# A change to a kernel

A Trainium2 kernel in raw Bass. Each change is traced through the code before it is run; then its result is given, and at the end why.

## The inputs

From the reference program:

~~~python
D_MODEL = 1024
BATCH = 1
SEQ = 1024
DEPTH = 1
DEC_BATCH = 8
DEC_SEQ = 1
PAST_LEN = 2048
PAGE_SIZE = 128
HEAD_DIM = 64
A_HEADS = 8
KV_HEADS = 2
GROUP = A_HEADS // KV_HEADS
CMP_STRIDE = 16
CMP_LEN = 2 * CMP_STRIDE
SEL_BLOCK = 64
N_SELECT = 16
WINDOW = 512
Q_BLOCK = 128
ATTN_SCALE = HEAD_DIM ** -0.5
B_HEADS = 8
B_DK = 128
B_DV = 64
HGRN_CHUNK = 32
D_FF = 4 * D_MODEL
DEEPNORM_ALPHA = (2.0 * DEPTH) ** 0.25
DEEPNORM_BETA = (8.0 * DEPTH) ** -0.25
LN_EPS = 1e-5
NEG = -1e30
FORCE = 1e6
Q_A = A_HEADS * HEAD_DIM
KV_A = 2 * KV_HEADS * HEAD_DIM
GATE_A = 3 * A_HEADS
Q_B = B_HEADS * B_DK
F_B = B_HEADS * B_DK
I_B = B_HEADS * B_DV
G_B = B_HEADS * B_DV
MERGE = 2 * D_MODEL
SPLITS = (Q_A, KV_A, KV_A, KV_A, GATE_A, Q_B, F_B, I_B, G_B, MERGE)
D_IN = Q_A + 3 * KV_A + GATE_A + Q_B + F_B + I_B + G_B + MERGE
kernel_name = 'nsa_hgrn2_deepnorm_hybrid_step'
~~~

The reference program's inputs, by name, type and shape:

~~~text
x_prompt: float32 [1, 1024, 1024]
x_sample: float32 [8, 1, 1024]
cache_cmp_kv: float32 [1, 160, 128, 2, 2, 64]
cache_sel_kv: float32 [1, 160, 128, 2, 2, 64]
cache_win_kv: float32 [1, 8, 512, 2, 2, 64]
state_hgrn: float32 [1, 8, 8, 128, 64]
page_table: int32 [8, 16]
w_in: float32 [1, 1024, 6424]
cmp_w: float32 [1, 2, 32, 64, 64]
cmp_pos: float32 [1, 2, 32, 64]
hgrn_lb_logits: float32 [2, 1024]
hgrn_norm_g: float32 [1, 64]
w_br_a: float32 [1, 512, 1024]
w_br_b: float32 [1, 512, 1024]
w_out: float32 [1, 1024, 1024]
ln1_g: float32 [1, 1024]
ln1_b: float32 [1, 1024]
w_up: float32 [1, 1024, 4096]
w_down: float32 [1, 4096, 1024]
ln2_g: float32 [1, 1024]
ln2_b: float32 [1, 1024]
~~~

## The kernel

This version passes the check below. Parts that the changes do not touch are left out, as marked.

~~~python
from contextlib import ExitStack
import numpy as np
import concourse.bass as bass
from concourse import mybir
F32 = mybir.dt.float32
F32R = mybir.dt.float32r
BF16 = mybir.dt.bfloat16
I32 = mybir.dt.int32
U32 = mybir.dt.uint32
ALU = mybir.AluOpType
ACT = mybir.ActivationFunctionType
AX = mybir.AxisListType
P = 128
# ... lines 14 to 17 left out
NB = 8
T = SEQ + NB
# ... lines 20 to 27 left out
WINDOW = 512
# ... lines 29 to 31 left out
HG = 8
DV = 64
CH = 32
# ... lines 35 to 40 left out
NROW = NB * 8
# ... lines 42 to 44 left out
def constants():
# ... lines 46 to 60 left out
    row = np.arange(NROW)
# ... lines 62 to 73 left out
    at, out = 0, []
# ... lines 75 to 84 left out
def block_order():
    p, row = np.arange(P), np.arange(NROW)
# ... lines 87 to 98 left out
    at, out = 0, []
# ... lines 100 to 114 left out
class Steps:
    def __init__(self, eng, sem):
        self.eng, self.sem, self.n = eng, sem, 0
    def __call__(self, ins):
        ins.then_inc(self.sem, 1)
        self.n += 1
        self.eng.wait_ge(self.sem, self.n)
def hybrid_step(nc, x_p, x_s, c_cmp, c_sel, c_win, state, table, w_in, cmp_w, cmp_pos, lb_logits, norm_g,
                w_br_a, w_br_b, w_out, ln1_g, ln1_b, w_up, w_down, ln2_g, ln2_b, consts, kpos, dbias, before_d,
                y_p, y_s_out, cmp_p, sel_p, win_p, hg_p, cmp_s, sel_s, win_s, hg_s):
    with ExitStack() as ctx:
# ... lines 126 to 131 left out
        K = sb("consts_sb", [P, NC_])
        def const(name, rows=P):
            at, n = CONSTS[name]
            return K[0:rows, at:at + n]
        ident = const("ident")
        at, n = CONSTS["cmpmask"]
# ... lines 138 to 154 left out
        PS = ctx.enter_context(nc.psum_tensor("PS", [P, 8, 512], F32))
        xh_kept = nc.dram_tensor("x_high_kept", [P, KD * T], F32).ap().rearrange("p (k t) -> p k t", k=KD)
        vd_kept = nc.dram_tensor("v_decode_kept", [NB, HG * DV], F32).ap()
# ... lines 158 to 161 left out
        def view(at, *dims, rows=P):
            n = int(np.prod(dims))
            assert at + n <= ARENA, (at, n)
            v = arena[0:rows, at:at + n]
            names = "abcd"[:len(dims)]
            if len(dims) > 1:
                v = v.rearrange(f"p ({' '.join(names)}) -> p {' '.join(names)}",
                                **{names[i]: dims[i] for i in range(1, len(dims))})
            return v
# ... lines 171 to 203 left out
        hG = view(o_kept + 3 * T, T, rows=24)
        posrow = arena[64:65, o_kept + 3 * T:o_kept + 3 * T + SEQ]
        cmpT = view(o_kept + 2 * T, 4, NCMP_P, rows=HD)
        cmpK = view(o_kept + 2 * T + 4 * NCMP_P, 4, NCMP_P, rows=HD)
# ... lines 208 to 232 left out
        u_ps, u_act = sem("unit_chunk_ready"), sem("unit_chunk_copied")
# ... lines 234 to 323 left out
        P_win = view(o, NWIN, rows=NROW); o += NWIN
        P_cmp = view(o, NCMP_S, rows=NROW); o += NCMP_S
        P_sel = view(o, NSEL, rows=NROW)
        o += NSEL
        cmpbias = view(o, NCMP_S, rows=NROW); o += NCMP_S
        kcd = view(o, NB, NCMP_S); o += NB * NCMP_S
        vcd = view(o, NB, P); o += NB * P
        g64 = view(o, 24, rows=NROW); o += 24
        grow = view(o, 4, rows=NROW); o += 4
        dsm = view(o, 32, rows=NROW); o += 32
        o += 5 * NBLK_S - 1
        pnew = view(o, 2, NB, rows=NROW); o += 16
        pnewT = view(o, 2, NROW, rows=NB); o += 128
        xt2 = view(o, 2, 2048)
        tmp1 = view(o + 4096, 2, 2, NCMP_S, rows=HD)
# ... lines 339 to 407 left out
        at, n = CONSTS["causal"][0], NB * DV
        sth = K[:, at:at + n].rearrange("p (b v) -> p b v", b=NB)
# ... lines 410 to 417 left out
        Ub = view(o, NCH, DV); o += NCH * DV
        Sb = view(o, NCH, DV); o += NCH * DV
# ... lines 420 to 423 left out
        whH_end = o
        vt = view(X_B - NQ * 512, NQ, 512)
        xa = rounded("x_high_a", aT_at, 0, 4, T)
        xb = rounded("x_high_b", arena_at, X_B, 4, T)
# ... lines 428 to 434 stand in the diff
        sqb = view(o, NQ, DV); o += NQ * DV
        dec = view(o, NCH); o += NCH
        hsm = view(o, 96); o += 96
        lbt = view(o, 6, HG); o += 6 * HG
        ngt = view(o, 1); o += 1
        dfk = view(o, 2, HG, NB); o += 2 * HG * NB
        qz = view(o, HG, NB, NB); o += HG * NB * NB
# ... lines 442 to 446 left out
        U_IB = NU_ATT
        def unit_f(h):
            return U_IB + 4 + 2 * h + h // 2
        def unit_q(h):
# ... lines 451 to 459 stand in the diff
        vt_ps, vt_dve = sem("v_turned"), sem("v_tokens_copied")
        hf, hl, hs, he, hk = (sem("forget_ready"), sem("log_done"), sem("cumulated"), sem("decay_exp_done"), sem("keys_ready"))
        w_ps, w_act, w_dve = sem("hgrn_products"), sem("hgrn_copied_act"), sem("hgrn_copied_dve")
        s_s, r_act, on_s = sem("states_done"), sem("rms_done"), sem("normed_out")
# ... lines 464 to 466 left out
        dg_ps, dg_dve, sd_pool = sem("decode_state_products"), sem("decode_out_steps"), sem("decode_state_steps")
        vd_out, vk_pool = sem("decode_v_stored"), sem("decode_kv_products")
# ... lines 469 to 544 left out
        NS = NG - 2
# ... lines 546 to 649 left out
        def _(sp):
# ... lines 651 to 759 left out
            sp.dma_start(lng[:, 0, :], ln1_g.to_broadcast([P, D])).then_inc(ln_in, 16)
            sp.dma_start(lng[:, 1, :], ln1_b.to_broadcast([P, D])).then_inc(ln_in, 16)
# ... lines 762 to 768 left out
            for g in range(NG):
# ... lines 770 to 775 left out
                if g == NS:
                    sp.dma_start(lng[:, 0, :], ln2_g.to_broadcast([P, D])).then_inc(ln2_in, 16)
                    sp.dma_start(lng[:, 1, :], ln2_b.to_broadcast([P, D])).then_inc(ln2_in, 16)
                    sp.wait_ge(dn_ps, product(NS, 0, 0))
                rows = w_down[0, 2 * P * g:2 * P * (g + 1), :]
# ... lines 781 to 783 left out
                else:
                    sp.dma_start(wdn[:, g % 2], rows.rearrange("(j p) c -> p j c", p=P)).then_inc(wd_in[g % 2], 16)
# ... lines 786 to 823 left out
        def unit_matmuls(pe, n):
# ... lines 825 to 827 left out
            if n == U_IB + 1:
                for tiles in (range(4), range(4, KD)):
                    if tiles[0]:
                        pe.wait_ge(xh_in, 48)
                    for ci, (c0, cn) in enumerate(CHUNKS):
                        if not tiles[0]:
                            pe.wait_ge(u_act, 3 * n + ci - 2)
# ... lines 835 to 840 left out
            for ci, (c0, cn) in enumerate(CHUNKS):
                x = 3 * n + ci
                if x >= 3:
                    pe.wait_ge(u_act, x - 2)
# ... lines 845 to 856 left out
        def _(pe):
# ... lines 858 to 897 left out
            def cmp_parts():
                pe.wait_ge(cw_in, 16 * 16)
                pe.wait_ge(u_act, 3 * 2)
# ... lines 901 to 920 left out
            def kv_turn(t):
                n = toks(t)
                if t == 0:
                    pe.wait_ge(cp_dve, 4)
                    pe.wait_ge(u_act, 3 * 7)
# ... lines 926 to 933 left out
                pe.transpose(PS[0:n, bank + 1, 256:280], hG[0:24, P * t:P * t + n], ident[0:24, 0:24]).then_inc(kt_ps, 1)
# ... lines 935 to 947 left out
            def scores(j):
# ... lines 949 to 956 left out
                if j < 3:
                    pe.wait_ge(u_act, 3 * (NU_ATT - 1) + j + 1)
# ... lines 959 to 1038 left out
            def turn_parts(n):
                pe.wait_ge(o_act, 2 * n + 1)
                for a in range(3):
                    mm = pe.transpose(PS[:, 6 + n % 2, P * a:P * (a + 1)], out_parts(n)[:, P * a:P * (a + 1)], ident)
                mm.then_inc(ot_ps, 1)
            def turn_sum(n):
                pe.wait_ge(os_dve, 2 * n + 2)
                pe.transpose(PS[:, 6 + n % 2, 3 * P:4 * P], out_sum(n), ident).then_inc(ot_ps, 1)
# ... lines 1047 to 1065 left out
            def window_turn(b):
# ... lines 1067 to 1070 left out
                for a in range(4):
                    mm = pe.transpose(PS[:, 4 + b % 2, P * a:P * (a + 1)], window_raw(b)[:, 256 * a:256 * a + P], ident)
# ... lines 1073 to 1091 left out
            def cmp_turn(n):
                pe.wait_ge(*page_loaded(n))
                for a, (c, par, q) in enumerate((c, par, q) for c in range(2) for par in range(2) for q in range(4)):
# ... lines 1095 to 1097 left out
                    mm = pe.transpose(PS[:, a // 4, P * (a % 4):P * (a % 4 + 1)], page_buffer(n)[:, at:at + P], ident)
# ... lines 1099 to 1115 left out
            def cmp_v_turn(b):
                pe.wait_ge(kv_d, b + 1)
                pe.transpose(PS[:, 4 + 2 * (b % 2), 256:384], vct[:, b % 2, :], ident).then_inc(vc_ps, 1)
# ... lines 1119 to 1125 left out
            def sel_turn(m, s):
# ... lines 1127 to 1135 left out
                for a in range(4):
                    at = 256 * (4 * s + a)
                    mm = pe.transpose(PS[:, 4 + s, P * a:P * (a + 1)], page_buffer(16 + m)[:, at:at + P], ident)
# ... lines 1139 to 1149 left out
            for m in range(16):
# ... lines 1151 to 1164 left out
                if m in (7, 8):
                    pe.wait_ge(rank_s, 1)
                    blocked = mask16[:, :, :, :].rearrange("p c j f -> p (c j f)")[:, 0:4 * (NBLK_S - 1)]
                    for s in range(2):
                        mm = pe.matmul(PS[NROW * s:NROW * (s + 1), 2 + (m - 7), :], spread16[:, :],
                                       blocked.unsqueeze(1).to_broadcast([P, 4, P]), start=False, stop=(m == 7),
                                       skip_group_check=True)
                    mm.then_inc(rk_ps, 1)
                if m == 10:
                    pe.wait_ge(pc_dve, 2)
                    pe.wait_ge(wp_dve, 2)
                    for a in range(4):
                        pe.transpose(PS[:, 6, NROW * a:NROW * (a + 1)], P_win[:, P * a:P * (a + 1)], ident[0:NROW, 0:NROW])
                    pe.transpose(PS[:, 6, 4 * NROW:5 * NROW], P_cmp, ident[0:NROW, 0:NROW])
                    pe.transpose(PS[0:NB, 7, 0:NROW], pnew[:, 1, :], ident[0:NROW, 0:NROW]).then_inc(tw_ps, 1)
            first_halves(pe)
            pe.wait_ge(tw_dve, 2)
            for a in range(16):
                if a % 8 == 0:
                    pe.wait_ge(sl_dve, a // 8 + 1)
                mm = pe.transpose(PS[:, 3 + a // 8, NROW * (a % 8):NROW * (a % 8 + 1)], P_sel[:, P * a:P * (a + 1)],
                                  ident[0:NROW, 0:NROW])
# ... lines 1187 to 1190 left out
            pe.transpose(PS[0:NB, 7, NROW:2 * NROW], pnew[:, 0, :], ident[0:NROW, 0:NROW]).then_inc(ts_ps, 1)
# ... lines 1192 to 1220 left out
            for ci, (c0, cn) in enumerate(CHUNKS):
                if ci == 2:
                    pe.wait_ge(pv8_dve, NB + 1)
                    for a in range(2):
                        mm = pe.transpose(PS[:, 7, P * a:P * (a + 1)], acc8[:, a, :], ident)
# ... lines 1226 to 1235 left out
            for t in range(NQ + 1):
# ... lines 1237 to 1239 left out
                pe.wait_ge(u_act, 3 * (U_IB + 4))
                for j in range(4):
                    mm = pe.transpose(PS[0:n, 5 + t % 3, P * j:P * (j + 1)], ibT[:, j, P * t:P * t + n], ident)
                mm.then_inc(vt_ps, 1)
            unit_matmuls(pe, unit_q(0))
# ... lines 1245 to 1250 left out
            def turn_out(h):
                pe.wait_ge(on_s, h + 1)
                for s in (9, 10):
                    bank = wbank(h, s)
                    for j in range(4):
                        mm = pe.transpose(PS[:, bank, P * j:P * (j + 1)], onb[:, 4 * (s - 9) + j, :], ident)
# ... lines 1257 to 1264 stand in the diff
                if t == 0:
                    pe.wait_ge(*copied(wstep(h, 3)))
                    wbank(h, 8)
                for j in range(4):
                    rows = slice(CH * j, CH * (j + 1))
                    pe.matmul(PS[rows, 3 + wstep(h, 8) % 5, DV * t:DV * (t + 1)], atm[rows, t, :], vt[rows, t, DV * h:DV * (h + 1)],
                              start=(t == 0), stop=False, skip_group_check=True)
            def out_states(h, t):
                if t == 0:
                    pe.wait_ge(s_s, NCH * (h + 1) - 1)
                for j in range(4):
                    c = 4 * t + j
                    if c:
                        mm = pe.matmul(PS[CH * j:CH * (j + 1), 3 + wstep(h, 8) % 5, DV * t:DV * (t + 1)],
# ... lines 1279 to 1282 left out
            def turn_decayed(h):
                pe.wait_ge(hk, h + 1)
                for s in (0, 1):
                    bank = wbank(h, s)
                    for j in range(4):
                        t = 4 * s + j
                        mm = pe.transpose(PS[:, bank, P * j:P * (j + 1)], lcb[:, P * t:P * (t + 1)], ident)
                    mm.then_inc(w_ps, 1)
            def unit_and_heads(n, h, turned=None):
                pe.wait_ge(w_in_s[n % WR], 32 * (n // WR + 1))
                pe.wait_ge(wl_dve, n + 1)
                for ci, (c0, cn) in enumerate(CHUNKS):
                    x = 3 * n + ci
                    pe.wait_ge(u_act, x - 2)
                    for k in range(KD):
                        mm = split_product(pe, unit_out(x, P, cn), [whH[:, n % 2, k, :]], [wl[:, n % WR, k, :]],
                                           [x_high(k)[:, c0:c0 + cn]], [xl[:, k, c0:c0 + cn]], start=(k == 0),
                                           stop=(k == KD - 1))
                        if k == KD - 1:
                            mm.then_inc(u_ps, 1)
                        if ci == 2 and k == 4 and h is not None:
                            for t in range(NQ):
                                out_inner(h, t)
                            for t in range(NQ):
                                out_states(h, t)
                        if ci == 2 and k == 4 and turned is not None:
                            turn_decayed(turned)
            for h in range(HG):
                if h and h % 2 == 0:
                    unit_and_heads(unit_f(h + 1), h - 1, h)
                elif h == 0:
                    unit_matmuls(pe, unit_f(1))
                    turn_decayed(0)
# ... lines 1316 to 1326 left out
                at = [wbank(h, 4 + j) for j in range(4)]
                for t in range(NQ):
                    for j in range(4):
                        rows = slice(CH * j, CH * (j + 1))
                        mm = pe.matmul(PS[:, at[j], DV * t:DV * (t + 1)], kkt[rows, t, :], vt[rows, t, DV * h:DV * (h + 1)],
                                       start=True, stop=True)
                        if t == NQ - 1:
                            mm.then_inc(w_ps, 1)
                if h + 1 < HG:
                    unit_matmuls(pe, unit_q(h + 1))
                if h and h % 2 == 0:
                    turn_out(h - 1)
                if h + 1 < HG:
                    pe.wait_ge(u_act, 3 * unit_q(h + 1) + 1)
                    state_out(h)
                if h % 2 == 0:
                    unit_and_heads(unit_g(h // 2), h, HG - 1 if h == HG - 2 else None)
            def merge_gate(s, ab, h=None):
                i, ci = s // 3, s % 3
                c0, cn = CHUNKS[ci]
                n = U_M + 3 * i + ab
                if ci == 0:
                    pe.wait_ge(wl_dve, gate_split(i, ab) + 1)
# ... lines 1350 to 1361 left out
            pe.wait_ge(u_act, 3 * U_M)
# ... lines 1363 to 1365 left out
            state_out(HG - 1)
            merge_gate(1, 0)
            pe.wait_ge(*copied(wstep(HG - 1, 6)))
            merge_gate(1, 1, HG - 1)
            pe.wait_ge(m_act, 2)
            pe.wait_ge(dg_dve, 4)
            merge_gate(2, 0)
# ... lines 1373 to 1379 stand in the diff
            pe.wait_ge(*copied(wstep(HG - 1, 7)))
            pe.wait_ge(*copied(wstep(HG - 1, 10)))
            for s in range(NM):
                i, ci = s // 3, s % 3
# ... lines 1384 to 1419 left out
            def turn_x1(p):
# ... lines 1421 to 1423 left out
                for half in range(2):
                    if p >= 2:
                        pe.wait_ge(x1l_dve, 2 * (p - 2) + half + 1)
                    for j in range(4):
                        k = 4 * half + j
                        mm = pe.transpose(PS[:, 4 + 2 * (p % 2) + half, P * j:P * j + n], x1[0:n, t, P * k:P * (k + 1)],
                                          ident[0:n, 0:n])
# ... lines 1431 to 1494 left out
            def down_decode(g):
                pe.wait_ge(wd_in[g % 2], 16 * (g // 2 + 1))
                pe.wait_ge(sqd_dve, 2 * (g + 1))
                for c in range(4):
                    j, half = c // 2, c % 2
                    rows = wd_raw[:, c, :] if g < NS else wdn[:, g % 2, j, 512 * half:512 * (half + 1)]
                    mm = pe.matmul(PS[32 * c:32 * c + NB, 4, :], ud[:, g % 2, j, :], rows,
                                   start=(g == 0), stop=(g == NG - 1), skip_group_check=True)
                mm.then_inc(dd_ps, 1)
            def down(g, p):
                pe.wait_ge(ul_dve, MIXED + 4 * g + p + 1)
                for m, (a, b, first) in enumerate(PRODUCTS):
# ... lines 1507 to 1511 left out
                    for i, (h, w) in enumerate(((hp_high[p][:, a - 1, :], wp_high[:, b, :]), (hp_high[p][:, a - 1, :], part_low(b)),
                                                (hp_low[p][:, a, :], wp_high[:, b, :]))):
                        mm = pe.matmul(PS[:, 5 + d % 3, :], h, w, start=(first and i == 0), stop=(i == 2), skip_group_check=True)
# ... lines 1515 to 1539 left out
        def _(act):
# ... lines 1541 to 1550 left out
            def unit_copy(n, chunks=range(3)):
                v, c, m, dst, fn = units[n]
                for ci in chunks:
                    c0, cn = CHUNKS[ci]
                    act.wait_ge(u_ps, 3 * n + ci + 1)
                    act.activation(dst[0:m, c0:c0 + cn], unit_out(3 * n + ci, m, cn), fn).then_inc(u_act, 1)
            def stage_q(n, parts=range(4)):
                cols = slice(512 * (n % 2), 512 * (n % 2 + 1))
                for p in parts:
# ... lines 1560 to 1564 left out
                    act.activation(dst, q, ACT.Copy, scale=HD ** -0.5).then_inc(q_s, 1)
# ... lines 1566 to 1568 left out
            for n in range(NU_ATT):
# ... lines 1570 to 1585 left out
                if n == 6:
                    act.wait_ge(cp_ps, 2)
                    act.wait_ge(u_act, 3 * 5)
# ... lines 1589 to 1593 left out
                if n == NU_ATT - 1:
# ... lines 1595 to 1597 left out
                    act.activation(small[:, 63:64], ident[:, 0:1], ACT.Exp)
                    act.wait_ge(ka_pool, 3)
                unit_copy(n)
            def exp(j):
# ... lines 1602 to 1609 left out
                if not wc:
                    n = P * (i + 1)
                    act.activation(probs(j, 0, n), sc[:, 0:n], ACT.Exp,
                                   bias=small[:, 16 * (j % 4):16 * (j % 4) + 1],
                                   accum_out=sums(j // 4)[:, 2 + two:3 + two]).then_inc(e_act, 1)
                else:
                    n = P * min(i + 1, 5)
                    for w, (c0, cn) in enumerate(((0, n), (n, NCMP_P))):
                        act.activation(probs(j, c0, cn), sc[:, c0:c0 + cn], ACT.Exp, bias=small[:, 16 * (j % 4) + w:16 * (j % 4) + w + 1],
# ... lines 1619 to 1667 left out
            for n in range(16):
                if n == 1:
                    act.wait_ge(ws_dve, 3)
                    act.activation(P_win, P_win, ACT.Exp, bias=dsm[:, 2:3], accum_out=dsm[:, 5:6]).then_inc(wx_act, 1)
# ... lines 1672 to 1681 left out
            for m in range(16):
# ... lines 1683 to 1692 left out
                if m == 2:
                    act.wait_ge(pc_max, 1)
                    act.activation(P_cmp, P_cmp, ACT.Exp, bias=dsm[:, 0:1], accum_out=dsm[:, 3:4]).then_inc(cm_act, 1)
            act.wait_ge(sm_dve, 1)
            act.activation(P_sel, P_sel, ACT.Exp, bias=dsm[:, 1:2], accum_out=dsm[:, 4:5]).then_inc(sl_act, 1)
# ... lines 1698 to 1702 left out
            for n in range(U_IB, unit_q(0) + 1):
# ... lines 1704 to 1724 left out
            def decay(h):
# ... lines 1726 to 1730 left out
                act.activation(lfb, lcb, ACT.Exp, scale=-1.0).then_inc(he, 1)
                act.wait_ge(he, 2 * h + 1)
                act.activation(lcb, lcb, ACT.Exp).then_inc(he, 1)
            def rms_factors(h):
                act.wait_ge(lb_s, h + 1)
                act.activation(hsm[:, 8:16], hsm[:, 0:8], ACT.Sqrt, scale=1.0 / DV, bias=hsm[:, 95:96]).then_inc(r_act, 1)
            decay(0)
            for h in range(HG):
# ... lines 1739 to 1755 left out
                if h + 1 < HG:
                    if h >= 1:
                        act.wait_ge(w_ps, wstep(h - 1, 8) + 1)
                    unit_copy(unit_q(h + 1))
                    if unit_q(h + 1) + 2 < U_M + 2:
                        split_high(act, unit_q(h + 1) + 2, whH[:, unit_q(h + 1) % 2])
# ... lines 1762 to 1774 left out
                act.wait_ge(g_ps, gate_done(s, ab))
                act.activation(gate_value(s, ab), PS[:, gate_bank(s, ab), 0:T // 3], ACT.Sigmoid).then_inc(m_act, 1)
            act.wait_ge(hk, HG)
            for ab in range(2):
# ... lines 1779 to 1785 stand in the diff
                sigmoid(2, ab)
            act.wait_ge(w_ps, wstep(HG - 1, 8) + 1)
            for ab in range(2):
                split_high(act, U_M + 3 + ab, whM[:, 2 + ab])
# ... lines 1790 to 1838 left out
            def deviation(p):
                n = toks(LN_ORDER[p])
                act.wait_ge(ln_v, p + 1)
                act.activation(rstd[0:n, 0:1], mv[0:n, 1:2], ACT.Sqrt, bias=epsb[0:n, :]).then_inc(ln_r, 1)
# ... lines 1843 to 1927 left out
            for p, t in enumerate(LN2_ORDER):
# ... lines 1929 to 1931 left out
                act.activation(rstd2[0:n, t, 0:1], mv2[0:n, t, 1:2], ACT.Sqrt, bias=epsb[0:n, :]).then_inc(ln_r, 1)
                if p < NQ:
                    act.activation(rstd2[0:n, t, 2:3], mv2[0:n, t, 0:1], ACT.Copy, scale=-1.0).then_inc(ln_r, 1)
                    act.wait_ge(ln_r, at + 2)
                    act.wait_ge(l2_f, p + 1)
                    act.activation(rstd2[0:n, t, 2:3], rstd2[0:n, t, 2:3], ACT.Copy, scale=rstd2[0:n, t, 1:2]).then_inc(ln_r, 1)
                    act.wait_ge(ln_r, at + 3)
                    act.activation(x1[0:n, t, gpsimd_columns(p)], x1[0:n, t, gpsimd_columns(p)], ACT.Identity,
                                   scale=rstd2[0:n, t, 1:2], bias=rstd2[0:n, t, 2:3]).then_inc(ln_r, 1)
                    if p in SHARED:
                        act.activation(shared_half(p), x1[:, t, 512:D], ACT.Identity, scale=rstd2[:, t, 1:2],
                                       bias=rstd2[:, t, 2:3]).then_inc(ln_r, 1)
        @block.vector
        def _(dve):
# ... lines 1946 to 1960 left out
            for half in range(2):
                dve.tensor_scalar(idx[:, half, :], PS[:, 7, 0:NB], 16.0, const("half")[:, half:half + 1],
                                  ALU.mult, ALU.add).then_inc(ix_s, 1)
            for n in range(4, 6):
                split_low(dve, n, n, whA[:, n % 2])
            cps = Steps(dve, cp_dve)
# ... lines 1967 to 1970 left out
            for c in range(2):
                s = slice(2 * c, 2 * c + 2)
                ins = dve.scalar_tensor_tensor(
                    out=cmpK[:, s, 0:NCMP_P - 1],
                    in0=PS[0:HD, 4:6, c * NCMP_P:(c + 1) * NCMP_P - 1],
                    scalar=cb[0:HD, c:c + 1], in1=cmpT[:, s, 1:NCMP_P], op0=ALU.add, op1=ALU.add)
# ... lines 1977 to 2028 left out
            def slope_row(n, parts=range(4)):
                cols = slice(512 * (n % 2), 512 * (n % 2 + 1))
                for p in parts:
                    two = p // 2
                    if p % 2 == 0:
                        if n >= 2 and p == 0:
                            dve.wait_ge(ss_ps, 16 * (n - 1))
                        dve.tensor_scalar(q2[two][64:65, cols], const("fresh")[64:65, cols], 0.0, 2.0 ** -(2 * (n // 2) + two + 1),
                                          ALU.mult, ALU.add).then_inc(q_row, 1)
# ... lines 2038 to 2067 left out
            def maxima(j):
# ... lines 2069 to 2081 left out
                dve.tensor_reduce(nm[:, 0:1], sc[:, 0:n], AX.X, ALU.max, negate=True).then_inc(m_dve, 1)
# ... lines 2083 to 2133 left out
            dve.tensor_reduce(dsm[:, 16:18], pnew, AX.X, ALU.add).then_inc(nw_dve, 1)
# ... lines 2135 to 2137 left out
            wn = Steps(dve, ws_dve)
# ... lines 2139 to 2142 left out
            wn(dve.tensor_tensor(P_win[:, 0:WINDOW], P_win[:, 0:WINDOW], PS[0:NROW, 6, :], ALU.add))
            dve.wait_ge(nw_dve, 1)
            wn(dve.tensor_copy(P_win[:, WINDOW:NWIN], dsm[:, 17:18]))
            wn(dve.tensor_reduce(dsm[:, 2:3], P_win, AX.X, ALU.max, negate=True))
            def window_probs():
                dve.wait_ge(wx_act, 1)
                ds(dve.reciprocal(dsm[:, 9:10], dsm[:, 5:6]))
# ... lines 2150 to 2153 left out
            def blocks_of(b):
# ... lines 2155 to 2157 left out
                for c in range(2):
                    for g in range(2):
                        dst = kcd[:, b, :] if c == 0 else vct[:, b % 2, :]
                        ins = dve.scalar_tensor_tensor(
                            out=dst[HD * g:HD * (g + 1), 0:NCMP_S - 1],
                            in0=PS[0:HD, 4 + 2 * (b % 2) + c, NCMP_S * g:NCMP_S * (g + 1) - 1],
                            scalar=cb[0:HD, c:c + 1], in1=tmp1[:, c, g, 1:NCMP_S], op0=ALU.add, op1=ALU.add)
# ... lines 2165 to 2183 left out
            def cmp_scores():
                dve.wait_ge(rk_ps, 1)
                dve.wait_ge(tb_in, 32)
                ds(dve.tensor_tensor(P_cmp, PS[0:NROW, 6, 0:NCMP_S], cmpbias, ALU.add))
                dve.tensor_reduce(dsm[:, 0:1], P_cmp, AX.X, ALU.max, negate=True).then_inc(pc_max, 1)
            def cmp_probs():
                dve.wait_ge(cm_act, 1)
                ds(dve.tensor_scalar(dsm[:, 6:7], dsm[:, 3:4], 1e-30, None, ALU.max))
                ds(dve.reciprocal(dsm[:, 7:8], dsm[:, 6:7]))
                dve.tensor_scalar(P_cmp, P_cmp, dsm[:, 7:8], None, ALU.mult).then_inc(pc_dve, 1)
            other = imp[:, 0:NBLK_S].unsqueeze(1).to_broadcast([P, RANK_J, NBLK_S])
            own_ = imp_own.unsqueeze(2).to_broadcast([P, RANK_J, NBLK_S])
            mine = ranking("mine")
            def importance():
# ... lines 2198 to 2200 left out
                ds(dve.tensor_reduce(imp_free[:, 0:NBLK_S - 1], PS[:, 7, 0:NCMP_S].rearrange("p (b r) -> p b r", r=4),
                                     AX.X, ALU.add))
                ds(dve.tensor_tensor(imp_free, imp_free, ranking("free"), ALU.mult))
                ds(dve.tensor_tensor(imp, imp_free, ranking("forced"), ALU.add))
            def ties():
                ds(dve.tensor_tensor(own_parts, imp.rearrange("p (c j) -> p j c", c=RANK_C),
                                     mine.unsqueeze(1).to_broadcast([P, RANK_J, RANK_C]), ALU.mult))
                ds(dve.tensor_reduce(imp_own, own_parts, AX.X, ALU.add))
                dve.tensor_tensor(rk1, other, own_, ALU.is_gt)
                ds(dve.tensor_tensor(rk2, other, own_, ALU.is_equal))
            def rank():
                ds(dve.tensor_tensor(rk2, rk2, ranking("before").rearrange("p (j b) -> p j b", j=RANK_J), ALU.mult))
                ds(dve.tensor_tensor(rk1, rk1, rk2, ALU.add))
                ds(dve.tensor_reduce(rank5, rk1, AX.X, ALU.add))
                ds(dve.tensor_scalar(mask5, rank5, N_SELECT - 0.5, NEG, ALU.is_gt, ALU.mult))
                for c in range(RANK_C):
                    ins = dve.tensor_scalar(mask16[:, c, :, :], mask5.unsqueeze(2).to_broadcast([P, RANK_J, 4]),
# ... lines 2218 to 2222 left out
            def add_scores(half):
# ... lines 2224 to 2226 left out
                for s in range(2):
                    cols = P_sel[:, 1024 * half + 512 * s:1024 * half + 512 * (s + 1)]
                    ins = dve.tensor_tensor(cols, cols, PS[NROW * s:NROW * (s + 1), 2 + half, :], ALU.add)
# ... lines 2230 to 2235 left out
            for m in range(16):
# ... lines 2237 to 2260 left out
                if m == 10:
                    ds(dve.tensor_reduce(dsm[:, 18:19], P_sel[:, 0:1024], AX.X, ALU.max, negate=True))
# ... lines 2263 to 2267 left out
            ds(dve.tensor_reduce(dsm[:, 19:20], P_sel[:, 1024:NSEL], AX.X, ALU.max, negate=True))
            dve.tensor_tensor(dsm[:, 1:2], dsm[:, 18:19], dsm[:, 19:20], ALU.min).then_inc(sm_dve, 1)
            dve.wait_ge(sl_act, 1)
            ds(dve.reciprocal(dsm[:, 8:9], dsm[:, 4:5]))
# ... lines 2272 to 2296 left out
            hv = Steps(dve, hd)
            split_low(dve, U_IB + 2, U_IB + 2, whH[:, U_IB % 2])
            dve.wait_ge(small_in, 64)
            hv(dve.tensor_tensor(lbt[:, 2, :], lbt[:, 0, :], lbt[:, 1, :], ALU.max))
            hv(dve.tensor_tensor(lbt[:, 3, :], lbt[:, 0, :], lbt[:, 2, :], ALU.subtract))
            hv(dve.tensor_tensor(lbt[:, 4, :], lbt[:, 1, :], lbt[:, 2, :], ALU.subtract))
            split_low(dve, U_IB + 3, U_IB + 3, whH[:, (U_IB + 3) % 2])
            dve.wait_ge(lb_act, 2)
            hv(dve.tensor_tensor(lbt[:, 5, :], lbt[:, 3, :], lbt[:, 4, :], ALU.add))
            hv(dve.reciprocal(lbt[:, 2, :], lbt[:, 5, :]))
            hv(dve.tensor_tensor(lbt[:, 0, :], lbt[:, 3, :], lbt[:, 2, :], ALU.mult))
            hv(dve.tensor_scalar(lbt[:, 1, :], lbt[:, 0, :], -1.0, 1.0, ALU.mult, ALU.add))
            hv(dve.memset(atm, 0.0))
            hv(dve.memset(qz, 0.0))
            hv(dve.memset(hsm[:, 95:96], LN_EPS))
            for n in range(U_IB + 4, unit_q(0) + 1):
                split_low(dve, n, n, whH[:, n % 2])
            for t in range(NQ + 1):
                n = toks(t)
                dve.wait_ge(vt_ps, t + 1)
                dve.tensor_copy(vt[:, t, :] if t < NQ else vdec, PS[0:n, 5 + t % 3, :]).then_inc(vt_dve, 1)
            split_low(dve, unit_f(1), unit_f(1), whH[:, unit_f(1) % 2])
            maskb = const("hgmask").bitcast(U32)
            def turned_out(h):
                dve.wait_ge(u_act, 3 * (unit_g(h // 2) + 1))
                hv(dve.tensor_copy(gbd[:, h // 2, :], gb[:, SEQ:T]))
# ... lines 2323 to 2329 left out
            def prepare(h):
                par = h % 2
                dve.wait_ge(u_act, 3 * (unit_f(h) + 1))
                dve.tensor_scalar(fT[:, par, :], fT[:, par, :], lbt[:, 1, h:h + 1], lbt[:, 0, h:h + 1], ALU.mult, ALU.add
# ... lines 2334 to 2337 left out
                hv(dve.tensor_scalar(kf, fT[:, par, :], -1.0, 1.0, ALU.mult, ALU.add))
                hv(dve.tensor_copy(dfk[:, 0, h, :], fT[:, par, SEQ:T]))
                hv(dve.tensor_copy(dfk[:, 1, h, :], kf[:, SEQ:T]))
                dve.wait_ge(hl, h + 1)
                dve.tensor_tensor_scan(lcb, const("fresh"), lfb, 0.0, ALU.mult, ALU.add).then_inc(hs, 1)
                dve.wait_ge(he, 2 * h + 2)
                dve.wait_ge(u_act, 3 * (unit_q(h) + 1))
                hv(dve.tensor_copy(qz[:, h, :, :].rearrange("p a b -> p (a b)")[:, 0:NB * NB:NB + 1], qT[:, par, SEQ:T]))
                hv(dve.tensor_tensor(qT[:, par, 0:SEQ], qT[:, par, 0:SEQ], lcb, ALU.mult))
                hv(dve.tensor_copy(dec, lcb[:, CH - 1:SEQ:CH]))
                hv(dve.tensor_tensor(kf[:, 0:SEQ], kf[:, 0:SEQ], lfb, ALU.mult))
                dve.tensor_tensor(lcb.rearrange("p (c i) -> p c i", c=NCH), kf[:, 0:SEQ].rearrange("p (c i) -> p c i", c=NCH),
                                  dec.unsqueeze(2).to_broadcast([P, NCH, CH]), ALU.mult).then_inc(hk, 1)
                dve.wait_ge(hk, h + 1)
            def out_squares(h):
# ... lines 2353 to 2356 left out
                hv(dve.tensor_tensor(sqb, osb, osb, ALU.mult))
                dve.tensor_reduce(hsm[:, 0:8], sqb, AX.X, ALU.add).then_inc(lb_s, 1)
            def out_normed(h, factors):
                dve.wait_ge(r_act, factors)
                hv(dve.reciprocal(hsm[:, 16:24], hsm[:, 8:16]))
                if h % 2 == 0 and h >= 2:
                    dve.wait_ge(w_ps, wstep(h - 1, 10) + 1)
# ... lines 2364 to 2369 stand in the diff
                    split_low(dve, unit_q(h + 1), unit_q(h + 1), whH[:, unit_q(h + 1) % 2])
                if h and h % 2 == 0:
                    out_squares(h - 1)
                for s in (2, 3):
                    i = wstep(h, s)
                    dve.wait_ge(w_ps, i + 1)
                    dve.copy_predicated(atm[:, 4 * (s - 2):4 * (s - 1), :].rearrange("p t c -> p (t c)"), maskb,
                                        PS[:, 3 + i % 5, 0:P]).then_inc(w_dve, 1)
                n = unit_q(h + 1) + 1 if h + 1 < HG else U_M
                for n1 in range(n, n + (1 if n < U_M else 2)):
# ... lines 2380 to 2385 stand in the diff
                        if h >= 1:
                            dve.wait_ge(hg_out, 16 * h)
                    if c == 0:
                        ins = dve.tensor_copy(Sb[:, 0, :], Ub[:, 0, :])
                    else:
                        ins = dve.scalar_tensor_tensor(out=Sb[:, c, :], in0=Sb[:, c - 1, :], scalar=dec[:, c:c + 1],
                                                       in1=Ub[:, c, :], op0=ALU.mult, op1=ALU.add)
                    ins.then_inc(s_s, 1)
                    dve.wait_ge(s_s, NCH * h + c + 1)
                if h and h % 2 == 0:
                    turned_out(h - 1)
                if h + 1 < HG:
                    prepare(h + 1)
                    if h % 2 == 0 and n + 1 < U_M:
# ... lines 2400 to 2417 stand in the diff
            for j in range(4):
                ins = dve.scalar_tensor_tensor(out=rT[:, j, SEQ:T], in0=PS[:, 2, 480 + NB * j:480 + NB * (j + 1)],
                                               scalar=ngt[:, 0:1], in1=gbd[:, j, :], op0=ALU.mult, op1=ALU.mult)
            dve.drain().then_inc(ph, 1)
# ... lines 2422 to 2428 left out
            ms = Steps(dve, me_s)
# ... lines 2430 to 2436 left out
            def branches_whole(ci):
                dve.wait_ge(g_ps, products_done(3 * SPLIT_UNITS[-1] + 2))
                for x in range(4):
                    dve.tensor_tensor(part_of((aM, rT), x, ci), part_of((am_low, rt_low), x, ci).bitcast(F32),
                                      part_high(x, ci).bitcast(F32), ALU.add).then_inc(am_whole, 1)
# ... lines 2442 to 2449 left out
            for s in range(NM):
# ... lines 2451 to 2472 left out
                dve.tensor_tensor(mT[:, i, c0:c0 + cn], gate_value(s, 0), gate_value(s, 1), ALU.add).then_inc(m_dve2, 1)
# ... lines 2474 to 2476 left out
            lc = Steps(dve, ln_c)
            def norm(p, done):
# ... lines 2479 to 2487 left out
                lc(dve.reciprocal(rstd[0:n, 1:2], rstd[0:n, 0:1]))
                dve.scalar_tensor_tensor(out=y, in0=y, scalar=rstd[0:n, 1:2], in1=lng[0:n, 1, :], op0=ALU.mult, op1=ALU.add
# ... lines 2490 to 2504 left out
            for p, t in enumerate(LN_ORDER):
# ... lines 2506 to 2510 left out
                if t < NQ:
                    dve.scalar_tensor_tensor(out=x1[:, t, :], in0=xr[:, p % 2, :], scalar=ALPHA,
                                             in1=PS[:, 2 * (p % 2):2 * (p % 2) + 2, :].rearrange("p a n -> p (a n)"),
                                             op0=ALU.mult, op1=ALU.add).then_inc(f_dve, 1)
                else:
                    for half in range(2):
                        lc(dve.scalar_tensor_tensor(out=x1[0:NB, NQ, 512 * half:512 * (half + 1)],
                                                    in0=xr[0:NB, p % 2, 512 * half:512 * (half + 1)], scalar=ALPHA,
                                                    in1=PS[32 * half:32 * half + NB, 2 * (p % 2), :], op0=ALU.mult, op1=ALU.add))
                    for half in range(2):
                        y = x1[0:NB, NQ, 512 * half:512 * (half + 1)]
                        lc(dve.tensor_tensor(y, y, PS[64 + 32 * half:64 + 32 * half + NB, 2 * (p % 2), :], ALU.add))
                    y = x1[0:NB, NQ, 512:D]
                    dve.tensor_tensor(y, y, PS[0:NB, 2 * (p % 2) + 1, :], ALU.add).then_inc(f_dve, 1)
# ... lines 2525 to 2537 left out
            def add_decode(bank):
                for half in range(2):
                    y = x1[0:NB, NQ, 512 * half:512 * (half + 1)]
                    lc(dve.tensor_tensor(y, y, PS[64 + 32 * half:64 + 32 * half + NB, bank, :], ALU.add))
# ... lines 2542 to 2582 left out
            def reciprocal(p):
                t = LN2_ORDER[p]
                n = toks(t)
                dve.wait_ge(ln_r, norm_start(p) + 1)
                return dve.reciprocal(rstd2[0:n, t, 1:2], rstd2[0:n, t, 0:1])
            def scale_shared(p):
                dve.wait_ge(ln_r, norm_start(p) + 5)
                lc(dve.tensor_tensor(shared_half(p), shared_half(p), lng[:, 0, 512:D], ALU.mult))
                dve.tensor_tensor(x1[:, LN2_ORDER[p], 512:D], shared_half(p), lng[:, 1, 512:D], ALU.add).then_inc(y_s, 1)
            def add_down(d, t, half, earlier):
# ... lines 2593 to 2596 left out
                dve.tensor_tensor(y, y, PS[:, 5 + d % 3, :], ALU.add).then_inc(dn_dve, 1)
            def add_product(g, p, m):
# ... lines 2599 to 2606 left out
                if m == 6:
                    y = x1[:, t, :].rearrange("p (h n) -> p h n", h=2)
                    ins = dve.tensor_tensor(y, y, sums.unsqueeze(1).to_broadcast([P, 2, 512]), ALU.add)
                else:
                    y = x1[:, t, 512 * half:512 * (half + 1)]
                    ins = dve.tensor_tensor(y, y, sums, ALU.subtract if m == 4 else ALU.add)
# ... lines 2613 to 2686 left out
            for e, (t, gs) in enumerate(LAST):
# ... lines 2688 to 2706 left out
                if p < NQ:
                    reciprocal(p).then_inc(l2_f, 1)
# ... lines 2709 to 2715 left out
            for half in range(2):
                y = x1[:, NQ - 1, 512 * half:512 * (half + 1)]
                dve.scalar_tensor_tensor(out=y, in0=y, scalar=rstd2[:, NQ - 1, 1:2], in1=lng[:, 1, 512 * half:512 * (half + 1)],
                                         op0=ALU.mult, op1=ALU.add).then_inc(y_s, 1)
        @block.gpsimd
        def _(pool):
            def store(t):
                rows = slice(P * t, P * (t + 1))
# ... lines 2724 to 2728 left out
                if t >= NQ // 2:
                    rows = slice(P * t - WINDOW, P * (t + 1) - WINDOW)
# ... lines 2731 to 2758 left out
            def load_page(n):
# ... lines 2760 to 2762 left out
                if n == 0:
                    pool.wait_ge(kept_out, 16)
                    pool.wait_ge(u_act, 3 * NU_ATT)
# ... lines 2766 to 2803 left out
            def load_state(h):
                pool.dma_start(sth, state[0, :, h].rearrange("b k v -> k b v")).then_inc(st_in, 16)
                for half in range(2):
                    rows = vd_kept[4 * half:4 * (half + 1), DV * h:DV * (h + 1)].unsqueeze(0).to_broadcast([P, 4, DV])
                    pool.dma_start(vdh[half], rows).then_inc(st_in, 16)
            pool.wait_ge(vt_dve, NQ + 1)
            pool.dma_start(vd_kept, vdec).then_inc(vd_out, 16)
            pool.wait_ge(vd_out, 16)
            load_state(0)
            for h in range(HG):
# ... lines 2814 to 2818 left out
                pool.tensor_tensor(sth, sth, dfk[:, 0, h, :].unsqueeze(2).to_broadcast([P, NB, DV]), ALU.mult).then_inc(sd_pool, 1)
                pool.wait_ge(vk_pool, 2 * (h + 1))
                pool.wait_ge(sd_pool, 3 * h + 1)
                for half in range(2):
                    s = sth[:, 4 * half:4 * (half + 1), :]
                    pool.tensor_tensor(s, s, vdh[half], ALU.add).then_inc(sd_pool, 1)
# ... lines 2825 to 2827 left out
                pool.dma_start(hg_s[0, :, h].rearrange("b k v -> k b v"), sth).then_inc(hgs_out, 16)
                if h + 1 < HG:
                    pool.wait_ge(hgs_out, 16 * (h + 1))
                    pool.wait_ge(dg_ps, h + 1)
# ... lines 2832 to 2834 left out
            def hidden_sums(g, p):
# ... lines 2836 to 2838 left out
                pool.tensor_tensor(h[:, 4, :], h[:, 0, :], h[:, 2, :], ALU.add).then_inc(l2_g, 1)
# ... lines 2840 to 2848 left out
            for p, t in enumerate(LN2_ORDER[:NQ]):
# ... lines 2850 to 2854 left out
                pool.tensor_tensor(y, y, lng[0:toks(t), 1, cols], ALU.add).then_inc(y_g, 1)
# ... lines 2856 to 2877 left out
~~~

## The check

Each version is built for the chip and then run in the instruction-level simulator with its race detector on. The run must end, and the outputs must be finite and agree with the reference within bounds. A version can fail by a data race, a semaphore race, a deadlock, NaN or inf, wrong values, a read of memory that it has not written, or a refusal by the build. The simulator fills memory that was never written with NaN and refuses most reads of bytes that still belong to an earlier tile.

## Change 1, to the kernel above

~~~diff
--- before.py
+++ after.py
@@ -428,7 +428,8 @@
         xb_first = rounded("x_high_b_first", arena_at, FIRST_XB, 4, T)
         wh_first = rounded("w_high_first", arena_at, FIRST_WH, KD, P)
         o = X_B + 4 * T
-        vdec = view(o, 512, rows=NB); o += 512
+        vdec = view(o, 512, rows=NB)
+        vspread = view(o, 512); o += 512
         gbd = view(o, 4, NB); o += 4 * NB
         onb = view(o, NQ, P); o += NQ * P
         osb = view(o, NQ, DV); o += NQ * DV
@@ -451,9 +452,9 @@
             return unit_f(h) + 1
         def unit_g(pair):
             return unit_q(2 * pair + 1) + 1
-        def decode_out(h, n=1):
-            at, row = T // 3 + DV * (h % 2), 32 * (h // 2)
-            return PS[row:row + NB, 0, at:at + DV * n]
+        def decode_out(group, h, n=1):
+            at = T // 3 + DV * (h % 2)
+            return PS[32 * group:32 * group + 2, 0, at:at + DV * n]
         def x_high(k):
             return xa[:, k, :] if k < 4 else xb[:, k - 4, :]
         small_in = sem("hgrn_small_loaded")
@@ -1257,8 +1258,11 @@
                     mm.then_inc(w_ps, 1)
             def state_out(h):
                 pe.wait_ge(sd_pool, 3 * (h + 1))
+                if h >= 2 and h % 2 == 0:
+                    pe.wait_ge(dg_dve, h // 2)
                 for b in range(NB):
-                    mm = pe.matmul(decode_out(h), qz[:, h, b, :], sth[:, b, :], start=(b == 0), stop=(b == NB - 1),
+                    first = b - b // 4
+                    mm = pe.matmul(decode_out(b % 4, h), qz[:, h, b, first:first + 2], sth[:, b, :], start=(b < 4), stop=(b >= 4),
                                    skip_group_check=True)
                 mm.then_inc(dg_ps, 1)
             def out_inner(h, t):
@@ -1373,7 +1377,8 @@
             pe.wait_ge(m_act, 3)
             pe.wait_ge(dg_dve, 8)
             for j in range(4):
-                mm = pe.transpose(PS[:, 2, 480 + NB * j:480 + NB * (j + 1)], vdec[:, P * j:P * (j + 1)], ident[0:NB, 0:NB])
+                mm = pe.matmul(PS[:, 2, 480 + NB * j:480 + NB * (j + 1)], vspread[:, P * j:P * (j + 1)],
+                               ident.rearrange("p (a r) -> p r a", a=4)[:, 0:2, :], start=True, stop=True)
             mm.then_inc(dg_ps, 1)
             merge_gate(2, 1)
             turn_out(HG - 1)
@@ -1779,7 +1784,7 @@
                 sigmoid(0, ab)
             sigmoid(1, 0)
             act.wait_ge(dg_dve, 6)
-            act.activation(hsm[0:NB, 32:40], hsm[0:NB, 24:32], ACT.Sqrt, scale=1.0 / DV, bias=hsm[0:NB, 95:96]).then_inc(r_act, 1)
+            act.activation(hsm[:, 32:40], hsm[:, 24:32], ACT.Sqrt, scale=1.0 / DV, bias=hsm[:, 95:96]).then_inc(r_act, 1)
             rms_factors(HG - 1)
             sigmoid(1, 1)
             for ab in range(2):
@@ -2364,6 +2369,15 @@
                 dve.tensor_tensor(onb[:, :, DV * (h % 2):DV * (h % 2 + 1)], osb,
                                   hsm[:, 16:24].unsqueeze(2).to_broadcast([P, NQ, DV]), ALU.mult).then_inc(on_s, 1)
                 dve.wait_ge(on_s, h + 1)
+            dv = Steps(dve, dg_dve)
+            def decode_pair(p):
+                if p == 0:
+                    dve.wait_ge(vd_out, 16)
+                    hv(dve.memset(vspread, 0.0))
+                dve.wait_ge(dg_ps, 2 * p + 2)
+                for j in range(4):
+                    ins = dve.tensor_copy(vspread[32 * j:32 * j + 2, 2 * DV * p:2 * DV * (p + 1)], decode_out(j, 2 * p, 2))
+                dv(ins)
             prepare(0)
             for h in range(HG):
                 if h + 1 < HG:
@@ -2380,6 +2394,8 @@
                     split_low(dve, n1, n1, whH[:, n1 % 2])
                 if h:
                     out_normed(h - 1, h)
+                if h and h % 2 == 0:
+                    decode_pair(h // 2 - 1)
                 for c in range(NCH):
                     if c == 0:
                         dve.wait_ge(*copied(wstep(h, 7)))
@@ -2400,18 +2416,14 @@
                         split_low(dve, n + 1, n + 1, whH[:, (n + 1) % 2])
                 if h % 2 == 0:
                     out_squares(h)
-            dv = Steps(dve, dg_dve)
-            dve.wait_ge(dg_ps, HG)
-            for h in range(0, HG, 2):
-                dv(dve.tensor_copy(vdec[:, DV * h:DV * (h + 2)], decode_out(h, 2)))
-            dv(dve.tensor_tensor(sqb[0:NB], vdec.rearrange("p (h v) -> p h v", h=HG), vdec.rearrange("p (h v) -> p h v", h=HG),
-                                 ALU.mult))
-            dv(dve.tensor_reduce(hsm[0:NB, 24:32], sqb[0:NB], AX.X, ALU.add))
+            decode_pair(HG // 2 - 1)
+            by_head = vspread.rearrange("p (h v) -> p h v", h=HG)
+            dv(dve.tensor_tensor(sqb, by_head, by_head, ALU.mult))
+            dv(dve.tensor_reduce(hsm[:, 24:32], sqb, AX.X, ALU.add))
             out_squares(HG - 1)
             dve.wait_ge(r_act, HG)
-            dv(dve.reciprocal(hsm[0:NB, 40:48], hsm[0:NB, 32:40]))
-            dv(dve.tensor_tensor(vdec.rearrange("p (h v) -> p h v", h=HG), vdec.rearrange("p (h v) -> p h v", h=HG),
-                                 hsm[0:NB, 40:48].unsqueeze(2).to_broadcast([NB, HG, DV]), ALU.mult))
+            dv(dve.reciprocal(hsm[:, 40:48], hsm[:, 32:40]))
+            dv(dve.tensor_tensor(by_head, by_head, hsm[:, 40:48].unsqueeze(2).to_broadcast([P, HG, DV]), ALU.mult))
             out_normed(HG - 1, HG + 1)
             turned_out(HG - 1)
             dve.wait_ge(dg_ps, HG + 1)
~~~

### Trace

1. Hunks in order.
 - `vspread` is a 128-row view over the 512 columns of `vdec`; the offset still grows by 512.
 - `decode_out(group, h, n)` now names PSUM bank 0, rows 32*group to 32*group+1, columns from T//3 + 64*(h%2).
 - `state_out` gains a wait on `dg_dve` at even h >= 2, and uses two-column windows of `qz` spread over four quadrants.
 - The final four PE transposes into bank 2 become matmuls of `vspread` with a rearranged `ident`.
 - The ACT square root takes all rows of `hsm`.
 - DVE gains `decode_pair`, called in the head loop at h = 2, 4, 6 and once after it.
 - The old tail copies of `vdec` go; square, reduce, reciprocal and scale act on 128 rows.

2. View bytes. `vdec` is stored by `pool.dma_start(vd_kept, vdec).then_inc(vd_out, 16)`. The first `decode_pair` does `dve.wait_ge(vd_out, 16)` and then `hv(dve.memset(vspread, 0.0))`, so the store has read the rows before they are cleared, and every row is written before the full-height square. `gbd` still starts 512 columns on. No space is added.

3. Does the window pick the right q? `qz[:, h, a, b]` is nonzero only on the diagonal, since the copy has stride NB+1 after a memset. `first = b - b // 4`: b=0 gives columns 0,1; b=3 gives 3,4; b=4 gives 3,4; b=7 gives 6,7. For b<4 the live column is row 0; for b>=4 it is row 1. Group j therefore holds batch j in row 0 and batch j+4 in row 1, each other term being zero. The values are right.

4. Accumulation flags. b=0..3 each have `start=True`, one per quadrant 0..3; b=4..7 accumulate into the same two rows and 64 columns. The Trainium skill's PSUM page says a first matmul clears bits over the bank in the quadrants written and leaves data alone. Head 1 therefore clears head 0's bits but keeps its columns 344..407, while writing 408..471. Unit products reuse bank 0 up to column 343, also without touching them. Each unit accumulation group is closed before `state_out` runs in the printed order. This closes on data.

5. Overwrite of a pair. `state_out(2)` rewrites columns 344..407 and waits `dg_dve` >= 1, raised by `dv(ins)` in `decode_pair(0)`. `state_out(4)` waits 2, `state_out(6)` waits 3. The increment rides on the fourth copy, and VectorE is strict FIFO, so the four reads precede it.

6. Does that wait deadlock? DVE at h=2 reaches `decode_pair(0)` after `w_ps` steps 2 and 3 of head 2, `out_normed(1, 2)` and `dg_ps >= 2`. `dg_ps` = 2 comes from `state_out(1)` in PE iteration 1. PE issues steps 2, 3 and head 1's outputs earlier in iteration 2 than `state_out(2)`. `turn_out(1)` waits `on_s` 2, given by `out_normed` before the pair. No cycle appears in the printed lines.

7. The moved read itself. `decode_pair(0)` reads PS rows 0-1, 32-33, 64-65, 96-97 of bank 0 while the head loop is still running; formerly the reads came after `dg_ps >= HG`. Which other engine uses bank 0 then? `unit_out` is left out, but several printed lines fix it: units wait `u_act, x - 2`, a rotation of three chunks; the work banks are `3 + i % 5`; the decode columns start at T//3 = 344, just past one chunk; and `state_out(h)` is preceded by `pe.wait_ge(u_act, 3 * unit_q(h + 1) + 1)`, that is, by the copying out of chunk 0. Chunk ci of a unit thus lies in bank ci, and chunk 0 in bank 0, with 128 output rows covering all four quadrants.

8. Trip h=2 on PE: `unit_and_heads(unit_f(3), 1, 2)`, the score steps, the four `wbank(2, 4..7)` products, then `unit_matmuls(pe, unit_q(3))`. Chunk 0 has x = 3*unit_q(3) and writes bank 0. Its printed wait is `u_act >= x - 2`, the previous unit's chunk 0 copied by ACT. Its low weights come from `split_low(dve, unit_q(h + 1), ...)`, which stands earlier in DVE's iteration 2 than `decode_pair(0)`. The only `dg_dve` wait added is inside `state_out(2)`, issued after this unit. The two-column reads may therefore fall while the matmul streams into bank 0.

9. Does anything else hold PE back until the reads end? DVE's order in iteration 2 is: split, `out_squares(1)`, two `copy_predicated`, split of the next unit, `out_normed(1, 2)`, `decode_pair(0)`, then the `Sb` scan. PE's products need `vt`, `kkt` and free work banks; the DVE copies of steps 2 and 3 finish before the pair. `turn_out(1)` waits `on_s`, but it stands after `unit_matmuls(pe, unit_q(3))`. Lines 827 and 1316 to 1326 are left out; none of the printed waits names `dg_dve`. In the other direction, DVE waits on `dg_ps` 2 and on `w_ps` (2,3), and neither waits for `unit_q(3)` to finish. The pair of accesses is unordered both ways.

10. ACT too: `unit_copy(unit_q(3))` reads bank 0 chunk 0, gated by `u_ps` and `w_ps`, with no tie to the DVE read. The columns are disjoint, but the Trainium skill's PSUM page says two engines on one bank and quadrant collide even at disjoint columns, reads against reads included. In the tail the old order kept this apart: `pe.wait_ge(dg_dve, 4)` precedes `merge_gate(2, 0)`. Trips h=4 and h=6 repeat the fault with `unit_q(5)` and `unit_q(7)`.

11. Remaining counts. Four pair steps give `dg_dve` 4; square 5, reduce 6, reciprocal 7, scale 8. The waits for 4, 6 and 8 still match. Rows with no data give a square root of LN_EPS, read from `hsm[:, 95:96]`, set on all rows, so the reciprocal is finite.

12. Final matmul. `ident.rearrange("p (a r) -> p r a", a=4)[:, 0:2, :]` orders columns as r*4+a and selects partition 32a+r, batch a+4r. Eight columns come out in batch order, into bank 2 columns 480+8j, up to 511. Both operands are SBUF and fully written. This is legal and correct.

13. Weighing: arithmetic, counts and liveness hold. The fault met first is the early DVE read of bank 0 in `decode_pair(0)`, which nothing orders against the PE write of chunk 0 of `unit_q(3)` or ACT's copy of it. The forecast is a PSUM bank conflict, reported as a data race; the remaining doubt is the unseen `unit_out` and the omitted waits.

Verdict before the run: it fails with a data race (chance of passing: 14 in 100).

### Result

The version failed with a data race.

~~~text
PsumBankConflict: PSUM bank conflict (core 0): DVE READ(PS) and the earlier PE WRITE(PS) both use PSUM bank 0, partitions 0-31, and nothing orders them: the earlier instruction is PE instruction #5092 and engine DVE is only synchronized with PE instructions through #5036.
Prior Instruction I-6826 :  PE Matmult out=[dt.float32@PS_set:[[4096, 128], [1, 344]]] in=[dt.float32r@x_high_b_69_set+3096:[[4128, 128], [1, 344]], dt.float32r@w_low_52_set+3968:[[4096, 128], [1, 128]]] start_tensor_calc=False stop_tensor_calc=True tile_size=(128, 128) tile_position=(0, 0)  update:S[unit_chunk_ready]++1
Current Instruction I-19817 : DVE TensorCopy wait:S[decode_state_products]>=2 out=[dt.float32@arena_set+28848:[[32328, 2], [1, 128]]] in=[dt.float32@PS_set+344:[[4096, 2], [1, 128]]] 
~~~

## Trying a fix

Steps 7 to 9 found this fault: the DVE copy is `decode_pair(0)`, waiting for `dg_ps` 2. PE #5092, 344 columns wide, fits chunk 0 of `unit_q(3)`; DVE knows PE only through #5036. The read needs a place where bank 0 is ordered on both sides.

~~~diff
--- before.py
+++ after.py
@@ -1314,4 +1314,5 @@
             for h in range(HG):
                 if h and h % 2 == 0:
+                    pe.wait_ge(dg_dve, h // 2)
                     unit_and_heads(unit_f(h + 1), h - 1, h)
                 elif h == 0:
@@ -2395,6 +2396,4 @@
                 if h:
                     out_normed(h - 1, h)
-                if h and h % 2 == 0:
-                    decode_pair(h // 2 - 1)
                 for c in range(NCH):
                     if c == 0:
@@ -2413,4 +2412,6 @@
                 if h + 1 < HG:
                     prepare(h + 1)
+                    if h % 2:
+                        decode_pair(h // 2)
                     if h % 2 == 0 and n + 1 < U_M:
                         split_low(dve, n + 1, n + 1, whH[:, (n + 1) % 2])
~~~

At odd h, `prepare(h + 1)` has waited for all copies of `unit_q(h + 1)`, and `dg_ps` covers `state_out(h)`. PE now waits for the pair before `unit_f(h + 2)`, so neither PE nor ACT touches bank 0 during the read. The pair needs nothing PE issues later, so no cycle appears. The `dg_dve` counts stay 1 to 4. What remains is the earlier `memset` of `vspread`, left-out waits, and the widened tail, not yet reached by a run. Chance of passing: 82 in 100.

The patched version passed the check.

The run confirms that the pair of accesses in bank 0 is ordered and the full check passes; the version was not run on a chip. This is a cure: DVE reads after all of `unit_q(h + 1)` is copied, and PE waits before the next unit. It gives up any overlap of that unit with the read. The wait kept in `state_out` is now redundant. Naming `unit_q(3)` rests on left-out lines.

## Why change 1 failed

The Trainium skill's PSUM page decides the case: two engines must be kept apart by bank and quadrant, not by column, so the read must be ordered against every access of another engine to its bank and quadrant, the earlier ones and the later ones. On a chip overlapping accesses would raise `PSUM_COLLISION` and mostly return wrong reads. Before the change, the copies stood outside the head loop, behind `dve.wait_ge(dg_ps, HG)`.

The trace in hindsight. The forecast was right. Steps 7 to 9 decided it. One wording in step 8 is false: the reads are not two-column reads. Each copy reads two rows by 128 columns, as `decode_out(j, 2 * p, 2)` and the message show; the conflict is the same. Step 7 inferred the bank from lines around the left-out `unit_out`; the message settles it with PS bank 0 and the `x_high_b` offset 3096 = 3 x 1032, which puts the chunk's first column at 0. Step 9's doubt over left-out waits is settled too: nothing orders the pair. Step 10's tail remark rests partly on unprinted gate banks. Its second fault, ACT's copy of the same chunk, was not reported; the patched version orders that copy after the read through PE's `dg_dve` wait and `u_ps`. The repeats at h=4 and h=6 were not reached by the failing run; the patch covers them with the same moved call and the same PE wait.

To carry over. When a PSUM read or write is moved from after a loop into it, list every other engine that uses the same bank and quadrant in the loop, even at other columns, and find the waits, direct or through a further engine, that put each of those uses before or after the moved access.
